# A change to a kernel

A Trainium2 kernel in raw Bass. Each change is traced through the code before it is run; then its result is given, and at the end why.

## The inputs

From the reference program:

~~~python
D_MODEL = 1024
BATCH = 1
SEQ = 512
DEPTH = 1
DEC_BATCH = 8
DEC_SEQ = 4
PAST_LEN = 512
PAGE_SIZE = 128
HEAD_DIM = 64
HEADS_PER_GROUP = 8
GROUP_WINDOWS = (128, 512, 2048)
GROUP_DILATIONS = (1, 4, 16)
N_GROUPS = 3
ATTN_HEADS = N_GROUPS * HEADS_PER_GROUP
ATTN_WIDTH = ATTN_HEADS * HEAD_DIM
ATTN_OUT_WIDTH = HEADS_PER_GROUP * HEAD_DIM
ROPE_THETA = 10000.0
CONV_DIM = D_MODEL
CONV_WIDTH = 31
N_BRANCHES = 2
IN_COLS = 3 * ATTN_WIDTH + 2 * CONV_DIM + N_BRANCHES * D_MODEL
PEER_HEADS = 8
N_KEYS = 128
N_EXPERTS = N_KEYS * N_KEYS
PEER_TOPK = 16
PEER_QDIM = 256
PEER_HALF = PEER_QDIM // 2
PEER_BLOCK = 256
RMS_EPS = 1e-6
LN_EPS = 1e-5
kernel_name = 'conformer_dilated_peer_hybrid_step'
F32 = jnp.float32
_drawn_inputs = setup_inputs
def setup_inputs(seed: int = 0) -> dict:
    key = jax.random.key(seed)
    ks = jax.random.split(key, 24)
    def nrm(k, shape, scale):
        return jax.random.normal(k, shape, F32) * scale
    lens = [min(w, PAST_LEN) for w in GROUP_WINDOWS]
    return {
        'x_prompt': nrm(ks[0], (BATCH, SEQ, D_MODEL), 1.0),
        'x_sample': nrm(ks[1], (DEC_BATCH, DEC_SEQ, D_MODEL), 1.0),
        'cache_kv_g1': nrm(ks[2], (DEPTH, DEC_BATCH, lens[0], 2, HEADS_PER_GROUP, HEAD_DIM), 1.0),
        'cache_kv_g2': nrm(ks[3], (DEPTH, DEC_BATCH, lens[1], 2, HEADS_PER_GROUP, HEAD_DIM), 1.0),
        'cache_kv_g3': nrm(ks[4], (DEPTH, DEC_BATCH, lens[2], 2, HEADS_PER_GROUP, HEAD_DIM), 1.0),
        'state_conv': nrm(ks[5], (DEPTH, DEC_BATCH, CONV_WIDTH - 1, CONV_DIM), 0.5),
        'norm1_w': 1.0 + nrm(ks[6], (DEPTH, D_MODEL), 0.02),
        'w_in': nrm(ks[7], (DEPTH, D_MODEL, IN_COLS), D_MODEL ** -0.5),
        'q_norm_w': 1.0 + nrm(ks[8], (DEPTH, HEAD_DIM), 0.02),
        'k_norm_w': 1.0 + nrm(ks[9], (DEPTH, HEAD_DIM), 0.02),
        'conv_w': nrm(ks[10], (DEPTH, CONV_WIDTH, CONV_DIM), CONV_WIDTH ** -0.5),
        'conv_b': nrm(ks[11], (DEPTH, CONV_DIM), 0.02),
        'conv_ln_g': 1.0 + nrm(ks[12], (DEPTH, CONV_DIM), 0.02),
        'conv_ln_b': nrm(ks[13], (DEPTH, CONV_DIM), 0.02),
        'w_conv_proj': nrm(ks[14], (DEPTH, CONV_DIM, D_MODEL), CONV_DIM ** -0.5),
        'w_attn_proj': nrm(ks[15], (DEPTH, ATTN_OUT_WIDTH, D_MODEL), ATTN_OUT_WIDTH ** -0.5),
        'w_out': nrm(ks[16], (DEPTH, D_MODEL, D_MODEL), D_MODEL ** -0.5),
        'norm2_w': 1.0 + nrm(ks[17], (DEPTH, D_MODEL), 0.02),
        'w_peer_q': nrm(ks[18], (DEPTH, D_MODEL, PEER_HEADS * PEER_QDIM), D_MODEL ** -0.5),
        'peer_sub_keys': nrm(ks[19], (DEPTH, PEER_HEADS, 2, N_KEYS, PEER_HALF), PEER_HALF ** -0.5),
        'expert_u': nrm(ks[20], (DEPTH, N_EXPERTS, D_MODEL), D_MODEL ** -0.5),
        'expert_v': nrm(ks[21], (DEPTH, N_EXPERTS, D_MODEL), PEER_HEADS ** -0.5),
    }
def setup_inputs(seed=0):
    import zlib
    import numpy as np
    out = dict(_drawn_inputs(seed))
    spreads = {}
    factors = {'q_norm_w': 19.938,
     'k_norm_w': 3.663,
     'conv_ln_g': 7.74,
     'conv_ln_b': 12.724,
     'norm2_w': 8.834}
    for name, (base, spread) in spreads.items():
        noise = np.random.default_rng([zlib.crc32(name.encode()), seed]).standard_normal(out[name].shape)
        drawn = base * np.exp(spread * noise) if base else spread * noise
        out[name] = __import__('jax').numpy.asarray(drawn.astype(out[name].dtype))
    for name, factor in factors.items():
        out[name] = (out[name] * factor).astype(out[name].dtype)
    return out
~~~

## The kernel

This version passes the check below. Parts that the changes do not touch are left out, as marked.

~~~python
from contextlib import ExitStack
import numpy as np
import concourse.bass as bass
from concourse import mybir
F32 = mybir.dt.float32
U32 = mybir.dt.uint32
ALU = mybir.AluOpType
ACT = mybir.ActivationFunctionType
AX = mybir.AxisListType.X
P = 128
D = 1024
DC = D // P
SEQ = 512
NT = SEQ // P
NB, NS = 8, 4
SMP = NB * NS
TOK = SEQ + SMP
PAST = 512
HD, HG, NG = 64, 8, 3
GW = HG * HD
AW = NG * GW
TAPS = 31
PAD = TAPS - 1
KEYS, TOPK, PH, HALF = 128, 16, 8, 128
# ... lines 25 to 28 left out
UPT = NT + 1
ACCW = HD + 2
C_ID, C_ONE, C_PREV, C_DIAG, C_STRIDE = 0, 128, 256, 384, 512
C_SELQ = 640
C_SELR = C_SELQ + 2 * SMP - 1
# ... lines 34 to 40 left out
def shape_constants():
# ... lines 42 to 58 left out
    half = HD // 2
    freq = (10000.0 ** (-np.arange(half, dtype=np.float64) / half)).astype(np.float32)
    m = np.arange(P)
    pos = [P * i + m for i in range(NT)] + [NT * m + i for i in range(NT)] + [PAST + m % NS]
    ang = (np.stack(pos).astype(np.float32)[:, :, None] * freq).astype(np.float64)
    trig = np.concatenate([np.cos(ang), -np.sin(ang), np.sin(ang)], axis=2).astype(np.float32)
    return c, np.ascontiguousarray(trig.transpose(1, 0, 2))
def tile_rows(i):
    return P if i < NT else SMP
# ... lines 68 to 75 stand in the diff
    NW = UNITS // UPT
    with ExitStack() as ctx:
        def sb(name, shape, dt=F32):
            return ctx.enter_context(nc.sbuf_tensor("f_" + name, shape, dt))
        def ps(name, shape):
            return ctx.enter_context(nc.psum_tensor("f_" + name, shape, F32))
        def sem(name):
            return ctx.enter_context(nc.semaphore("f_" + name))
        hT = sb("hT", [P, DC, TOK])
        wsb = sb("w", [P, 2, DC, 512])
# ... lines 86 to 97 left out
        qT = sb("qT", [P, 2, 4, SEQ])
        kT = sb("kT", [P, 2, 4, SEQ])
        vsb = sb("v", [P, 2, UPT, GW])
# ... lines 101 to 104 left out
        uT = sb("uT", [P, DC, PAD + SEQ])
        uS = sb("uS", [P, DC, NB, PAD + NS])
        sg = sb("sg", [P, 2, 512])
        gst = sb("gst", [P, 2, 512])
        vec = sb("vec", [P, DC, VEC])
        cw, cb, n1 = vec[:, :, 0:TAPS], vec[:, :, TAPS], vec[:, :, TAPS + 1]
        rows33 = gst[0:VEC, :, :].rearrange("p a b -> p (a b)")
# ... lines 112 to 129 left out
        chain = sem("chain")
        w_in = [sem("w_in0"), sem("w_in1")]
        z_ready = sem("z_ready")
# ... lines 133 to 151 left out
        sg_ready = sem("sg_ready")
        u_ready = sem("u_ready")
        g_ready = sem("g_ready")
        g_out = [sem("g_out0"), sem("g_out1")]
        cin_in = sem("cin_in")
# ... lines 157 to 191 stand in the diff
            return i == NT or (c == 1 and (g > 0 or i == NT - 1))
        def r_out_count(e):
            return 16 * sum(stored(qk_units[j]) for j in range(e % 3, e + 1, 3))
        def sub_batches(g, s):
            i, par = divmod(s, 2)
            heads = [par + 2 * j for j in range(4)]
            keys = [i - 1, i] if g == 0 and i else [i]
            return [(heads[:2], keys), (heads[2:], keys)] if g == 0 else [(heads, keys)]
# ... lines 200 to 210 stand in the diff
            eng.dma_start(xt[:, 0, :], a["x_prompt"][0, 0:P, :]).then_inc(x_in[0], 16)
            eng.dma_start(cst[:, :], a["consts"]).then_inc(small_in, 16)
            eng.dma_start(rows33[0:TAPS, :], a["conv_w"][0]).then_inc(small_in, 16)
            eng.dma_start(rows33[TAPS:TAPS + 1, :], a["conv_b"]).then_inc(small_in, 16)
            eng.dma_start(rows33[TAPS + 1:TAPS + 2, :], a["norm1_w"]).then_inc(small_in, 16)
            eng.dma_start(trig[:, :, :], trig_d).then_inc(small_in, 16)
            eng.dma_start(qkw[:, 0, :], a["q_norm_w"].to_broadcast([P, HD])).then_inc(small_in, 16)
            eng.dma_start(qkw[:, 1, :], a["k_norm_w"].to_broadcast([P, HD])).then_inc(small_in, 16)
            for i in range(1, UPT):
                if i >= 2:
                    eng.wait_ge(h_ready, i - 1)
                src = a["x_prompt"][0, P * i:P * (i + 1), :] if i < NT else a["x_sample"].rearrange("b s d -> (b s) d")
# ... lines 223 to 229 stand in the diff
                    eng.dma_start(wsb[:, m % 2, :, at:at + width], w_v[:, :, col:col + width]).then_inc(w_in[m % 2], 16)
        @block.gpsimd
        def _(eng):
            eng.memset(half_m[:, :], -0.5).then_inc(half_ready, 1)
            eng.memset(uT[:, :, 0:PAD], 0.0).then_inc(u_zero, 1)
# ... lines 235 to 239 left out
            for i in range(UPT):
                n = tile_rows(i)
                eng.wait_ge(sq_done, i + 1)
                eng.tensor_scalar(xss[0:n, 1:2], xss[0:n, 0:1], 1.0 / D, RMS_EPS, ALU.mult, ALU.add).then_inc(half_ready, 1)
                eng.wait_ge(half_ready, 2 + i)
                if i:
                    eng.wait_ge(h_ready, i)
                eng.tensor_tensor(xss[0:n, 2:3], xss[0:n, 1:2], half_m[0:n, 0:1], ALU.pow).then_inc(x_var, 1)
# ... lines 248 to 258 stand in the diff
                    eng.wait_ge(half_ready, own)
                    eng.tensor_tensor(ss[0:rows, 1, :], ss[0:rows, 1, :], half_m[0:rows, :], ALU.pow).then_inc(z_rstd, 1)
                    eng.wait_ge(z_rstd, e + 1)
                    if stored(n):
                        eng.wait_ge(r_ready, e + 1)
                        src = qkr[0:rows, e % 3, :]
                        if i < NT:
                            dst = a[f"kv{g}p"][0, 0].rearrange("t w h e -> t w (h e)")[:, 0, :]
                            dst = dst if g == 0 else order_view(dst, g, i)
                        elif c == 0:
                            dst = sc["q_smp"][g]
                        else:
# ... lines 271 to 277 stand in the diff
                        if i < NT:
                            dst = a[f"kv{g}p"][0, 0].rearrange("t w h e -> t w (h e)")[:, 1, :]
                            dst = dst if g == 0 else order_view(dst, g, i)
                        else:
                            dst = a[f"kv{g}s"][0].rearrange("b s w h e -> (b s) w (h e)")[:, 1, :]
                        eng.dma_start(dst, src).then_inc(v_out[g % 2], 16)
                    v += 1
                steps = attention_steps(n)
                if steps and steps[3] is not None:
                    g, s = steps[0], steps[3]
                    o = 8 * g + s
                    eng.wait_ge(st_ready, o + 1)
                    dst = order_view(sc["attn"][g][:, (s % 2) * 4 * ACCW:(s % 2 + 1) * 4 * ACCW], g, s // 2)
                    eng.dma_start(dst, st[:, o % 4, :, :].rearrange("p h w -> p (h w)")).then_inc(st_out[o % 4], 16)
            for t in range(GLU):
                eng.wait_ge(g_ready, t + 1)
                m, i = divmod(t, UPT)
                if i < NT:
                    eng.dma_start(sc["gates"][4 * m + i][:, 0:SEQ], gst[:, t % 2, :]).then_inc(g_out[t % 2], 16)
                else:
                    eng.dma_start(sc["gates"][4 * m:4 * m + 4][:, :, SEQ:TOK].rearrange("c p t -> p c t"),
                                  gst[:, t % 2, 0:4 * SMP].rearrange("p (c t) -> p c t", c=4)).then_inc(g_out[t % 2], 16)
            for j in range(3):
                eng.wait_ge(sc_ready, 2 * j + 2)
                if j == 0:
                    eng.dma_start(a["conv_p"][0, 0], xt[0:PAD, 0, :]).then_inc(so_out[0], 16)
                else:
                    eng.dma_start(a["conv_s"][0, 4 * j - 4:4 * j].rearrange("b r d -> (b r) d"), xt[0:4 * PAD, j % 2, :]).then_inc(so_out[j % 2], 16)
            eng.wait_ge(so_out[0], 32)
            eng.wait_ge(so_out[1], 16)
            for j in range(2):
                eng.wait_ge(g_out[j], 16 * GLU // 2)
                eng.wait_ge(v_out[j], 16 * sum(2 if g == 0 else UPT for g in range(j, NG, 2)))
            for j in range(3):
                eng.wait_ge(r_out[j], r_out_count(len(qk_units) - 3 + j))
# ... lines 313 to 315 left out
        def _(eng):
# ... lines 317 to 329 left out
            for i in range(UPT):
                n = tile_rows(i)
# ... lines 332 to 336 left out
            eng.wait_ge(hT_ready, UPT)
            t = 0
            o = 0
            for n in range(UNITS):
                m, g, c, i = unit(n)
                if i == 0:
# ... lines 343 to 349 stand in the diff
                elif i < NT:
                    col = i * P
                    for k in range(DC):
                        mm = eng.matmul(z[:, :], wsb[:, m % 2, k, col:col + P], hT[:, k, 0:SEQ], start=(k == 0), stop=(k == DC - 1))
                else:
                    for j in range(4):
                        for k in range(DC):
                            mm = eng.matmul(z[:, SMP * j:SMP * (j + 1)], wsb[:, m % 2, k, P * j:P * (j + 1)], hT[:, k, SEQ:TOK],
                                            start=(k == 0), stop=(k == DC - 1))
                mm.then_inc(z_ready, 1)
                if n - 1 in tr_units:
                    e = qk_units.index(n - 1)
# ... lines 362 to 368 left out
                steps = attention_steps(n)
                if steps:
                    ga, s_, t_, o_ = steps
# ... lines 372 to 393 left out
                    if o_ is not None:
                        if o:
                            eng.wait_ge(st_ready, o)
                        eng.wait_ge(v_ready, UPT * (ga + 1))
                        for b, (heads, keys) in enumerate(sub_batches(ga, o_)):
# ... lines 399 to 401 left out
                            for j, h in enumerate(heads):
                                at = (b * len(heads) + j) * HD
                                for x, key in enumerate(keys):
                                    mm = eng.matmul(op[:, at:at + HD], pt[:, q % 4, (j * nk + x) * P:(j * nk + x + 1) * P],
# ... lines 406 to 410 left out
            for j in range(3):
# ... lines 412 to 414 left out
                for c in range(DC):
                    src = uT[:, c, SEQ:SEQ + PAD] if j == 0 else st4[:, c, 4 * j - 4:4 * j, :].rearrange("p b r -> p (b r)")
                    mm = eng.transpose(pp[0:w, c // 4, (c % 4) * P:(c % 4 + 1) * P], src, ident)
                mm.then_inc(so_ready, 1)
        @block.scalar
        def _(eng):
            for i in range(UPT):
                n = tile_rows(i)
                eng.wait_ge(x_in[i % 2], 16 * (i // 2 + 1))
                if i:
                    eng.wait_ge(h_ready, i)
                eng.activation(squares[0:n, :], xt[0:n, i % 2, :], ACT.Square, accum_out=xss[0:n, 0:1]).then_inc(sq_done, 1)
            t = e = 0
# ... lines 428 to 441 stand in the diff
                            eng.wait_ge(u_ready, 3 * k)
                        eng.activation(sg[:, i, :], zp[n % 2][:, :], ACT.Sigmoid).then_inc(z_free_a, 1)
                    elif i == NT:
# ... lines 445 to 452 stand in the diff
                        eng.wait_ge(g_out[k % 2], 16 * (k // 2))
                        eng.wait_ge(g_ready, k - 1)
                    eng.activation(gst[:, k % 2, 0:w], zp[n % 2][:, 0:w], ACT.Sigmoid).then_inc(g_ready, 1)
                    eng.wait_ge(g_ready, k + 1)
                    eng.sem_inc(z_free_a, 1)
                if n - 1 in tr_units:
                    gt, ct, it = unit(n - 1)[1:]
# ... lines 460 to 465 left out
                steps = attention_steps(n)
                if steps:
                    ga, s_, t_, o_ = steps
# ... lines 469 to 494 left out
        def _(eng):
            count = {"chain": 0}
            def link(ins):
                count["chain"] += 1
                ins.then_inc(chain, 1)
                eng.wait_ge(chain, count["chain"])
# ... lines 501 to 510 left out
            for j in range(2):
                eng.wait_ge(cp_ready, j + 1)
                for c2 in range(2):
                    src = pp[:, c2, :].rearrange("p (c x) -> p c x", c=4)[:, :, 0:4 * PAD]
                    for c in range(4):
                        ins = eng.tensor_copy(uS[:, 4 * c2 + c, 4 * j:4 * j + 4, 0:PAD], src[:, c, :].rearrange("p (b r) -> p b r", b=4))
# ... lines 517 to 527 left out
            for i in range(UPT):
                n = tile_rows(i)
# ... lines 530 to 534 left out
                at = P * i
                for b in range(2):
                    ins = eng.tensor_tensor(hT[:, 4 * b:4 * b + 4, at:at + n], pp[:, b, :].rearrange("p (c x) -> p c x", c=4)[:, :, 0:n],
                                            n1[:, 4 * b:4 * b + 4].unsqueeze(2).to_broadcast([P, 4, n]), ALU.mult)
                    if b:
# ... lines 540 to 552 stand in the diff
                    eng.wait_ge(z_rstd, e + 1)
                    fv += 1
                    signal(eng.tensor_tensor(qn[0:rows, :].rearrange("p (h d) -> p h d", h=HG), z[0:rows, :].rearrange("p (h d) -> p h d", h=HG),
                                             ss[0:rows, 1, :].unsqueeze(2).to_broadcast([rows, HG, HD]), ALU.mult), z_free_v, fv)
                    x = qn[0:rows, :].rearrange("p (h w d) -> p h w d", h=HG, w=2)
                    y = t2[0:rows, :].rearrange("p (h w d) -> p h w d", h=HG, w=2)
                    link(eng.tensor_tensor(t1[0:rows, :].rearrange("p (h d) -> p h d", h=HG), qn[0:rows, :].rearrange("p (h d) -> p h d", h=HG),
                                           rc[0:rows, c, table, :].unsqueeze(1).to_broadcast([rows, HG, HD]), ALU.mult))
                    for w in range(2):
                        link(eng.tensor_tensor(y[:, :, w, :], x[:, :, 1 - w, :],
                                               rs[0:rows, c, table, 32 * w:32 * w + 32].unsqueeze(1).to_broadcast([rows, HG, 32]), ALU.mult))
                    if e >= 3:
                        eng.wait_ge(tr_ready, sum(j in tr_units for j in qk_units[:e - 2]))
                        if r_out_count(e - 3):
# ... lines 567 to 573 stand in the diff
                    v += 1
                    ins = eng.tensor_copy(vsb[0:rows, g % 2, i, :], z[0:rows, :])
# ... lines 576 to 583 stand in the diff
                        u += 1
                        signal(eng.tensor_tensor(uT[:, ch, PAD:PAD + SEQ], z[:, :], sg[:, i - 2, :], ALU.mult), u_ready, u)
                        fv += 1
                        eng.sem_inc(z_free_v, 1)
                    elif i == NT:
                        eng.wait_ge(sg_ready, k + 1)
                        u += 1
                        for ch in range(2):
                            ins = eng.tensor_tensor(uS[:, 2 * k + ch, :, PAD:PAD + NS], z[:, (2 + ch) * SMP:(3 + ch) * SMP].rearrange("p (b s) -> p b s", b=NB),
                                                    sg[:, 0, ch * SMP:(ch + 1) * SMP].rearrange("p (b s) -> p b s", b=NB), ALU.mult)
                            if ch == 0:
                                link(ins)
# ... lines 596 to 601 stand in the diff
                    if s_ is not None:
                        for b, (heads, keys) in enumerate(sub_batches(ga, s_)):
                            q = sub_no[ga, s_, b]
                            so = 8 * ga + s_
                            nh, w = len(heads), P * len(keys)
# ... lines 607 to 613 left out
                            link(eng.scalar_tensor_tensor(out=sv, in0=ap_[q % 2][:, 0:nh * w].rearrange("p (h k) -> p h k", h=nh), scalar=QK_SCALE,
                                                          in1=mask.unsqueeze(1).to_broadcast([P, nh, w]), op0=ALU.mult, op1=ALU.add))
# ... lines 616 to 622 left out
                        o += 1
            eng.wait_ge(z_ready, UNITS)
            for c in range(DC):
                ins = eng.tensor_copy(st4[:, c, :, :], uS[:, c, :, NS:NS + PAD])
                if c == DC - 1:
# ... lines 628 to 649 stand in the diff
            return ctx.enter_context(nc.sbuf_tensor("s_" + name, shape, dt))
        def sem(name):
            return ctx.enter_context(nc.semaphore("s_" + name))
        k1 = sb("k1", [P, 2, GW])
        k2 = sb("k2", [P, 2, NS, GW])
# ... lines 655 to 665 left out
        S3 = sb("S3", [P, HG, NB])
# ... lines 667 to 682 left out
        chain = sem("chain")
# ... lines 684 to 694 left out
        def cache(g, b, w):
            rows = a[f"cache_kv_g{g + 1}"][0, b].rearrange("l w h e -> l w (h e)")[:, w, :]
            if g == 1:
                return rows.rearrange("(m r) x -> m r x", r=NS)
            if g == 2:
                return rows.rearrange("(m r) x -> m r x", r=16)[:, 0:NS, :]
            return rows
        block = ctx.enter_context(nc.Block())
        @block.sync
        def _(eng):
            for b in range(NB):
# ... lines 706 to 711 left out
                qrow = [sc["q_smp"][g][NS * b:NS * (b + 1), :] for g in range(NG)]
# ... lines 713 to 715 left out
            for b in range(NB):
# ... lines 717 to 724 left out
        def _(eng):
# ... lines 726 to 732 left out
            for g in range(NG):
                eng.dma_start(qn[:, g, :], sc["q_smp"][g]).then_inc(new_in, 16)
            for b in range(NB):
# ... lines 736 to 741 left out
            for b in range(NB):
# ... lines 743 to 751 left out
        def _(eng):
            count = [0]
            def link(ins):
                count[0] += 1
                ins.then_inc(chain, 1)
                eng.wait_ge(chain, count[0])
# ... lines 758 to 762 left out
            for b in range(NB):
# ... lines 764 to 766 left out
                link(eng.tensor_reduce(S[:, 0, :, NS * b:NS * (b + 1)].rearrange("p h s -> p s h"), by_head(pr1[:, 0, :, :]), AX, ALU.add))
                link(eng.tensor_tensor(pr3[:, 0, :], k3[:, s, :], q3[:, s, :], ALU.mult))
                link(eng.tensor_reduce(S3[:, :, b], pr3[:, 0, :].rearrange("p (h e) -> p h e", h=HG), AX, ALU.add))
                eng.wait_ge(pk_ready, b + 1)
                signal(eng.tensor_reduce(S[:, 1, :, NS * b:NS * (b + 1)].rearrange("p h s -> p s h"), by_head(pr2[:, s, :, :]), AX, ALU.add), k_used, b + 1)
            hb = [S[:, g, :, :].rearrange("p h (b s) -> p (h b) s", s=NS) for g in range(NG)]
            def rowmask(at, rows=HG * NB):
                return cst[:, at:at + NS].unsqueeze(1).to_broadcast([P, rows, NS])
            link(eng.scalar_tensor_tensor(out=hb[0], in0=hb[0], scalar=QK_SCALE, in1=rowmask(C_NEW1), op0=ALU.mult, op1=ALU.add))
            link(eng.tensor_scalar(S[:, 1, :, :], S[:, 1, :, :], QK_SCALE, None, ALU.mult))
            link(eng.tensor_tensor(hb[2], S3[:, :, :].rearrange("p h b -> p (h b)").unsqueeze(2).to_broadcast([P, HG * NB, NS]), rowmask(C_KEEP), ALU.mult))
            signal(eng.scalar_tensor_tensor(out=hb[2], in0=hb[2], scalar=QK_SCALE, in1=rowmask(C_DROP), op0=ALU.mult, op1=ALU.add), S_ready, 1)
# ... lines 779 to 781 left out
            link(eng.tensor_reduce(N[:, :, :], by_head(pn[:, :, :]), AX, ALU.add))
            link(eng.tensor_scalar(N[:, NS:6, :], N[:, NS:6, :], QK_SCALE, None, ALU.mult))
            link(eng.scalar_tensor_tensor(out=N[:, 0:NS, :], in0=N[:, 0:NS, :], scalar=QK_SCALE,
                                          in1=cst[0:SMP, C_BACK:C_BACK + NS].unsqueeze(2).to_broadcast([SMP, NS, HG]), op0=ALU.mult, op1=ALU.add))
# ... lines 786 to 796 left out
            link(eng.tensor_reduce(mx[:, :], R[:, :, :], AX, ALU.add))
            link(eng.tensor_reduce(den[:, 0, :], mx[:, :].rearrange("p (g h) -> p h g", g=NG), AX, ALU.add))
            link(eng.tensor_reduce(den[:, 1, :], N[:, :, :].rearrange("p d h -> p h d"), AX, ALU.add))
            link(eng.tensor_tensor(den[:, 0, :], den[:, 0, :], den[:, 1, :], ALU.add))
# ... lines 801 to 804 left out
            for b in range(NB):
# ... lines 806 to 809 left out
                link(eng.tensor_reduce(pw[:, s, :], PT[:, 2 * HG:3 * HG, NS * b:NS * (b + 1)], AX, ALU.add))
# ... lines 811 to 818 left out
            for d in range(1, 6):
                link(eng.tensor_tensor(pn[:, 0, :], pn[:, 0, :], pn[:, d, :], ALU.add))
            eng.wait_ge(v_sum, NB)
            link(eng.tensor_tensor(pn[:, 0, :], pn[:, 0, :], acc[0:SMP, :], ALU.add))
# ... lines 823 to 830 left out
        def _(eng):
# ... lines 832 to 839 left out
            for b in range(NB):
# ... lines 841 to 843 left out
                for t in range(NS):
                    at = C_SELQ + SMP - 1 - (NS * b + t)
                    for x, pr in enumerate((pr1, pr2)):
                        eng.matmul(acc[0:SMP, :], cst[:, at:at + SMP], pr[:, s, t, :], start=(b == 0 and t == 0 and x == 0), stop=False)
                at = C_SELR + (SMP - NS) - NS * b
                eng.matmul(acc[0:SMP, :], cst[:, at:at + SMP], pr3[:, s, :], start=False, stop=(b == NB - 1)).then_inc(v_sum, 1)
def mix(nc, a, sc, cst, yT, hs):
    HC = 2 * PH
    with ExitStack() as ctx:
        def sb(name, shape, dt=F32, c=ctx):
            return c.enter_context(nc.sbuf_tensor("m_" + name, shape, dt))
        def sem(name):
            return ctx.enter_context(nc.semaphore("m_" + name))
        wcp = sb("wcp", [P, DC, D])
        wap = sb("wap", [P, 4, D])
        wo = sb("wo", [P, DC, D])
# ... lines 860 to 862 left out
        cw = sb("cw", [P, NG, HG])
        ho = sb("ho", [P, GW])
        tmp = sb("tmp", [P, GW])
        hoT = sb("hoT", [P, 4, TOK])
        stat = sb("stat", [P, 2, TOK])
        sqy = sb("sqy", [P, 2, TOK])
        gt = sb("gt", [P, 2, 2, TOK])
        mT = sb("mT", [P, DC, TOK])
        vec = sb("vec", [P, 3, DC])
        x1 = sb("x1", [P, D])
        h2 = sb("h2", [P, D])
        rms = sb("rms", [P, 4])
        h2T = yT
        sk = sb("sk", [P, HC, HALF])
        skT = sb("skT", [P, HC, KEYS])
        qp = sb("qp", [P, 2, TOK])
        scs = sb("scs", [P, 2, UPT, KEYS])
        bank = [ctx.enter_context(nc.psum_tensor(f"m_b{i}", [P, 512], F32)) for i in range(8)]
        w_in = sem("w_in")
# ... lines 882 to 884 left out
        chain = sem("chain")
# ... lines 886 to 924 left out
        def _(eng):
            with nc.allow_non_contiguous_dma("short rows of small inputs"):
# ... lines 927 to 929 left out
            for i in range(NT):
                if i:
                    eng.wait_ge(ag_used, i)
                for g in range(NG):
                    eng.dma_start(ag[:, g, :, :].rearrange("p h w -> p (h w)"), sc["attn"][g][P * i:P * (i + 1), :]).then_inc(ag_in, 16)
                if i == 0:
                    eng.dma_start(wcp[:, :, :], a["w_conv_proj"][0].rearrange("(k p) c -> p k c", p=P)).then_inc(w_in, 16)
                    eng.dma_start(wap[:, :, :], a["w_attn_proj"][0].rearrange("(k p) c -> p k c", p=P)).then_inc(w_in, 16)
                    eng.dma_start(sk[:, :, :], a["peer_sub_keys"][0].rearrange("h t k c -> k (h t) c")).then_inc(sk_in, 16)
                    eng.dma_start(wo[:, :, :], a["w_out"][0].rearrange("(k p) c -> p k c", p=P)).then_inc(wo_in, 16)
            for c in range(DC):
                if c >= 2:
                    eng.wait_ge(mix_ready, c - 1)
                for w in range(2):
                    eng.dma_start(gt[:, c % 2, w, :], sc["gates"][DC * w + c]).then_inc(g_in[c % 2], 16)
            for i in range(UPT):
                n = tile_rows(i)
                if i:
                    eng.wait_ge(x1_out, 32 * i)
                src = a["x_prompt"][0, P * i:P * (i + 1), :] if i < NT else a["x_sample"].rearrange("b s d -> (b s) d")
                eng.dma_start(x1[0:n, :], src).then_inc(x_in, 16)
# ... lines 951 to 958 left out
        def _(eng):
# ... lines 960 to 962 left out
            eng.tensor_tensor(stat[:, 1, :], stat[:, 1, :], rms[:, 3:4].to_broadcast([P, TOK]), ALU.pow).then_inc(rstd_ready, 1)
            for i in range(UPT):
                n = tile_rows(i)
                eng.wait_ge(x1_sq, i + 1)
                eng.tensor_scalar(rms[0:n, 1:2], rms[0:n, 0:1], 1.0 / D, RMS_EPS, ALU.mult, ALU.add).then_inc(half_ready, 1)
# ... lines 968 to 970 left out
                at = P * i
                eng.dma_start(sc["x1"][at:at + n, :], x1[0:n, :]).then_inc(x1_out, 16)
                eng.wait_ge(h2T_ready, i + 1)
                eng.dma_start(sc["h2"][at:at + n, :], h2[0:n, :]).then_inc(x1_out, 16)
                eng.wait_ge(x1_out, 32 * (i + 1))
            for j in range(HC):
                eng.wait_ge(sc_ready, j + 1)
                for i in range(UPT):
                    n = tile_rows(i)
                    eng.dma_start(sc["scores"][P * i:P * i + n, KEYS * j:KEYS * (j + 1)], scs[0:n, j % 2, i, :]).then_inc(sc_out[j % 2], 16)
            for j in range(2):
                eng.wait_ge(sc_out[j], 16 * UPT * HC // 2)
        @block.tensor
        def _(eng):
            ident = cst[:, C_ID:C_ID + P]
            for i in range(UPT):
                n = tile_rows(i)
                src = ho if i < NT else hs
# ... lines 989 to 992 left out
                for c in range(4):
                    mm = eng.transpose(bank[0][:, P * c:P * c + n], src[0:n, P * c:P * (c + 1)], cst[0:n, C_ID:C_ID + n])
# ... lines 995 to 1001 left out
            for k in range(DC):
                eng.matmul(bank[2][:, :], ones, yT[:, k, 0:SEQ], start=(k == 0), stop=(k == DC - 1))
            for k in range(DC):
                mm = eng.matmul(bank[3][:, 0:SMP], ones, yT[:, k, SEQ:TOK], start=(k == 0), stop=(k == DC - 1))
            mm.then_inc(sum_ready, 1)
            eng.wait_ge(d_ready, 1)
            for k in range(DC):
                eng.wait_ge(sq_ready, k + 1)
                eng.matmul(bank[2][:, :], ones, sqy[:, k % 2, 0:SEQ], start=(k == 0), stop=(k == DC - 1))
                eng.matmul(bank[3][:, 0:SMP], ones, sqy[:, k % 2, SEQ:TOK], start=(k == 0), stop=(k == DC - 1)).then_inc(sq_used, 1)
            eng.wait_ge(w_in, 32)
            eng.wait_ge(hoT_ready, UPT)
            eng.wait_ge(skT_ready, 1)
            eng.wait_ge(var_ready, 1)
            for c in range(DC):
# ... lines 1017 to 1019 left out
                for k in range(4):
                    w = wap[:, k, P * c:P * (c + 1)]
                    eng.matmul(ba[:, :], w, hoT[:, k, 0:SEQ], start=(k == 0), stop=(k == 3))
                for k in range(4):
                    w = wap[:, k, P * c:P * (c + 1)]
                    eng.matmul(bs[:, SMP:2 * SMP], w, hoT[:, k, SEQ:TOK], start=(k == 0), stop=(k == 3))
                if c == 0:
                    eng.wait_ge(y_ready, DC)
                for k in range(DC):
                    eng.matmul(bc[:, :], wcp[:, k, P * c:P * (c + 1)], yT[:, k, 0:SEQ], start=(k == 0), stop=(k == DC - 1))
                for k in range(DC):
                    mm = eng.matmul(bs[:, 0:SMP], wcp[:, k, P * c:P * (c + 1)], yT[:, k, SEQ:TOK], start=(k == 0), stop=(k == DC - 1))
# ... lines 1032 to 1034 left out
            def out_proj(i):
                n = tile_rows(i)
# ... lines 1037 to 1043 left out
            for i in range(UPT):
                n = tile_rows(i)
                if i + 1 < UPT:
# ... lines 1047 to 1053 left out
            eng.wait_ge(h2T_ready, UPT)
            def query(j):
# ... lines 1056 to 1060 left out
                for k in range(DC):
                    eng.matmul(bm[:, :], wq[:, (j // 4) % 2, k, P * (j % 4):P * (j % 4 + 1)], h2T[:, k, 0:SEQ], start=(k == 0), stop=(k == DC - 1))
                for k in range(DC):
                    mm = eng.matmul(bs[:, 0:SMP], wq[:, (j // 4) % 2, k, P * (j % 4):P * (j % 4 + 1)], h2T[:, k, SEQ:TOK], start=(k == 0), stop=(k == DC - 1))
                mm.then_inc(q_ready, 1)
            query(0)
            for j in range(HC):
# ... lines 1068 to 1072 left out
                for i in range(UPT):
                    n = tile_rows(i)
# ... lines 1075 to 1078 left out
        def _(eng):
            for i in range(NT):
                eng.wait_ge(c_max, i + 1)
                eng.activation(cw[:, :, :], cw[:, :, :], ACT.Exp).then_inc(c_exp, 1)
            for k in range(DC):
# ... lines 1084 to 1086 left out
                eng.activation(sqy[:, k % 2, :], yT[:, k, :], ACT.Square).then_inc(sq_ready, 1)
            eng.wait_ge(vec_in, 48)
            for k in range(DC):
                eng.wait_ge(yn_ready, k + 1)
                eng.activation(yT[:, k, :], yT[:, k, :], ACT.Silu, scale=vec[:, 0, k:k + 1], bias=vec[:, 1, k:k + 1]).then_inc(y_ready, 1)
            for i in range(UPT):
                n = tile_rows(i)
# ... lines 1094 to 1098 left out
            for j in range(HC):
# ... lines 1100 to 1102 left out
                eng.activation(qp[:, j % 2, 0:SEQ], bank[2 * (j % 2)][:, :], ACT.Copy)
                eng.activation(qp[:, j % 2, SEQ:TOK], bank[2 * (j % 2) + 1][:, 0:SMP], ACT.Copy).then_inc(qs_ready, 1)
        @block.vector
        def _(eng):
            count = [0]
            def link(ins):
                count[0] += 1
                ins.then_inc(chain, 1)
                eng.wait_ge(chain, count[0])
# ... lines 1112 to 1114 left out
            for i in range(NT):
# ... lines 1116 to 1120 left out
                for g in range(NG):
                    ins = eng.tensor_tensor(cw[:, g, :], mxs[g], cg[:, 0, :], ALU.subtract)
# ... lines 1123 to 1127 left out
                for g in range(NG):
                    link(eng.tensor_tensor(cg[:, 1 + g, :], cw[:, g, :], dns[g], ALU.mult))
                link(eng.tensor_tensor(cg[:, 1, :], cg[:, 1, :], cg[:, 2, :], ALU.add))
                link(eng.tensor_tensor(cg[:, 1, :], cg[:, 1, :], cg[:, 3, :], ALU.add))
# ... lines 1132 to 1136 left out
                for g in range(NG):
                    link(eng.tensor_tensor(cg[:, 5 + g, :], cw[:, g, :], cg[:, 4, :], ALU.mult))
# ... lines 1139 to 1141 left out
                    if g:
                        ins = eng.tensor_tensor(ho[:, :], ho[:, :], tmp[:, :], ALU.add)
# ... lines 1144 to 1150 left out
            eng.wait_ge(hp_ready, UPT)
            signal(eng.tensor_copy(hoT[:, :, SEQ:TOK], bank[0][:, :].rearrange("p (c t) -> p c t", c=4)[:, :, 0:SMP]), hoT_ready, UPT)
# ... lines 1153 to 1160 left out
            link(eng.tensor_scalar(stat[:, 0, 0:SEQ], bank[2][:, :], 1.0 / D, None, ALU.mult))
            link(eng.tensor_scalar(stat[:, 0, SEQ:TOK], bank[3][:, 0:SMP], 1.0 / D, None, ALU.mult))
            for k in range(DC):
                eng.tensor_tensor(yT[:, k, :], yT[:, k, :], stat[:, 0, :], ALU.subtract).then_inc(d_ready, 1)
            eng.wait_ge(d_ready, DC)
            eng.wait_ge(sq_used, DC)
            link(eng.tensor_scalar(stat[:, 1, 0:SEQ], bank[2][:, :], 1.0 / D, LN_EPS, ALU.mult, ALU.add))
            signal(eng.tensor_scalar(stat[:, 1, SEQ:TOK], bank[3][:, 0:SMP], 1.0 / D, LN_EPS, ALU.mult, ALU.add), var_ready, 1)
            eng.wait_ge(rstd_ready, 1)
            for k in range(DC):
                eng.tensor_tensor(yT[:, k, :], yT[:, k, :], stat[:, 1, :], ALU.mult).then_inc(yn_ready, 1)
            for c in range(DC):
# ... lines 1173 to 1175 left out
                link(eng.tensor_tensor(gt[:, c % 2, 0, 0:SEQ], gt[:, c % 2, 0, 0:SEQ], bc[:, :], ALU.mult))
# ... lines 1177 to 1200 left out
            for j in range(HC):
                eng.wait_ge(s_ready, j + 1)
                if j >= 2:
                    eng.wait_ge(sc_out[j % 2], 16 * UPT * (j // 2))
                link(eng.tensor_copy(scs[:, j % 2, 0:NT, :], bank[4 + 2 * (j % 2)][:, :].rearrange("p (i k) -> p i k", i=NT)))
                signal(eng.tensor_copy(scs[0:SMP, j % 2, NT, :], bank[5 + 2 * (j % 2)][0:SMP, 0:KEYS]), sc_ready, j + 1)
def peer(nc, a, sc, cst):
# ... lines 1208 to 1211 left out
    with ExitStack() as ctx:
        def sb(name, shape, dt=F32):
            return ctx.enter_context(nc.sbuf_tensor("p_" + name, shape, dt))
        def sem(name):
            return ctx.enter_context(nc.semaphore("p_" + name))
# ... lines 1217 to 1252 left out
        chain = sem("chain")
# ... lines 1254 to 1269 left out
        def _(eng):
            for i in range(UPT):
                n, s, at = tile_rows(i), i % 2, P * i
                if i >= 2:
                    eng.wait_ge(idx_ready, PH * (i - 1))
                eng.dma_start(sco[0:n, s, :], sc["scores"][at:at + n, :]).then_inc(sc_in[s], 16)
                if i == 0:
                    eng.dma_start(w2[:, :], a["norm2_w"].to_broadcast([P, D])).then_inc(w2_in, 16)
# ... lines 1278 to 1281 left out
                if i < NT:
                    eng.dma_start(y[:, s, :], sc["x1"][at:at + n, :]).then_inc(y_in[s], 16)
                    eng.dma_start(h2[:, s, :], sc["h2"][at:at + n, :]).then_inc(y_in[s], 16)
                else:
                    eng.wait_ge(y4_zero, 1)
                    eng.dma_start(y[0:n, s, :], sc["x1"][at:at + n, :]).then_inc(y_in[s], 16)
                    for r in range(4):
                        eng.dma_start(h2[n * r:n * (r + 1), s, :], sc["h2"][at:at + n, :]).then_inc(y_in[s], 16)
            eng.wait_ge(idx_ready, PH * UPT)
            for r in range(4):
                for dst, src in ((idx4, idx), (gw4, gw)):
                    eng.dma_start(dst[SMP * r:SMP * (r + 1), :], src[0:SMP, NT % 2, 32 * r:32 * (r + 1)]).then_inc(quad_in, 16)
# ... lines 1294 to 1300 left out
        def _(eng):
            for t in range(STEPS):
# ... lines 1303 to 1312 left out
                col = idx[:, tile % 2, k:k + 1] if tile < NT else idx4[:, k:k + 1]
                eng.indirect_dma_start(ring[:, t % RING, :], None, a["expert_uv"], bass.IndirectOffsetOnAxis(col, 0)).then_inc(row_in[t % RING], 16)
# ... lines 1315 to 1336 left out
        def _(eng):
            count = [0]
            def link(ins):
                count[0] += 1
                ins.then_inc(chain, 1)
                eng.wait_ge(chain, count[0])
# ... lines 1343 to 1351 left out
            def retrieve(i, h):
# ... lines 1353 to 1355 left out
                for p in range(2):
                    at = (2 * h + p) * KEYS
# ... lines 1358 to 1381 left out
            def add_v(t):
# ... lines 1383 to 1386 left out
                eng.scalar_tensor_tensor(out=y[:, s, :], in0=ring[:, t % RING, D:2 * D], scalar=wgt[:, t % 4:t % 4 + 1], in1=y[:, s, :],
                                         op0=ALU.mult, op1=ALU.add).then_inc(v_used, 1)
# ... lines 1389 to 1391 left out
            for t in range(STEPS):
# ... lines 1393 to 1397 left out
                eng.tensor_tensor_reduce(u, u, h2[:, tile % 2, :], 1.0, 0.0, ALU.mult, ALU.add, dots[:, t % 4:t % 4 + 1]).then_inc(dot_ready, 1)
# ... lines 1399 to 1418 left out
def program(nc, a):
    def scratch(name, shape):
        return nc.dram_tensor("x_" + name, shape, F32, kind="Internal").ap()
    sc = {"attn": [scratch(f"attn{g}", [SEQ, HG * ACCW]) for g in range(NG)],
# ... lines 1423 to 1425 left out
    with ExitStack() as ctx:
        cst = ctx.enter_context(nc.sbuf_tensor("cst", [P, C_W], F32))
        with ExitStack() as inner:
            yT = inner.enter_context(nc.sbuf_tensor("yT", [P, DC, TOK], F32))
            hs = inner.enter_context(nc.sbuf_tensor("hs", [SMP, GW], F32))
# ... lines 1431 to 1446 left out
~~~

## The check

Each version is built for the chip and then run in the instruction-level simulator with its race detector on. The run must end, and the outputs must be finite and agree with the reference within bounds. A version can fail by a data race, a semaphore race, a deadlock, NaN or inf, wrong values, a read of memory that it has not written, or a refusal by the build. The simulator fills memory that was never written with NaN and refuses most reads of bytes that still belong to an earlier tile. The race detector takes semaphore waits and drains, with what follows from them, as order. Queue order serves between TensorE's matmuls and transposes, except in the row-tile case below; on another engine it does not order a compute instruction's write after an earlier compute instruction's read, whatever the distance. It also counts as data races, when nothing orders them, two engines on one PSUM bank and 32-partition quadrant, reads included; two matmuls from different row tiles of one tiling mode into one bank and quadrant; and two Pool instructions in which different Q7 cores both read or both write the same 16 partitions, the cores being counted from each operand's start partition. A wait on an engine's compute instruction covers its earlier compute instructions. Most reads of SBUF or PSUM bytes last written under another tensor's name are refused, padding included.

## Change 1, to the kernel above

~~~diff
--- before.py
+++ after.py
@@ -68,8 +68,9 @@
 def order_view(rows, g, i):
     return rows[P * i:P * (i + 1)] if g == 0 else rows.rearrange("(m r) x -> r m x", r=NT)[i]
 def front(nc, a, sc, cst, yT, trig_d):
+    GLU = 4 * UPT
     QKV = NG * 3 * UPT
-    GLU = 4 * UPT
+    Q0, G0 = GLU, GLU + QKV
     UNITS = QKV + 2 * GLU
     SMALL = 7
     VEC = TAPS + 2
@@ -157,35 +158,34 @@
         cp_ready = sem("cp_ready")
         cs_ready = sem("cs_ready")
         u_zero = sem("u_zero")
+        conv_done = sem("conv_done")
         so_ready = sem("so_ready")
         sc_ready = sem("sc_ready")
         so_out = [sem("so_out0"), sem("so_out1")]
         st4 = hT[:, :, 0:NB * PAD].rearrange("p c (b r) -> p c b r", b=NB)
         w_v = a["w_in"][0].rearrange("(k p) c -> p k c", p=P)
         def w_cols(m):
-            if m < 9:
-                g, c = divmod(m, 3)
+            if m < 4:
+                base = 3 * AW + 256 * m
+                return [(base + D, 256, 0), (base, 256, 256)]
+            if m < 13:
+                g, c = divmod(m - 4, 3)
                 return [(c * AW + g * GW, 512, 0)]
-            if m < 13:
-                base = 3 * AW + 256 * (m - 9)
-                return [(base + D, 256, 0), (base, 256, 256)]
             return [(3 * AW + 2 * D + 512 * (m - 13), 512, 0)]
         def w_count(m):
             return 16 * sum(len(w_cols(j)) for j in range(m % 2, m + 1, 2))
         def unit(n):
             m, i = divmod(n, UPT)
-            return m, m // 3, m % 3, i
+            return m, (m - 4) // 3, (m - 4) % 3, i
         def freed_by_scalar(n):
-            if n < QKV:
-                return False
-            if n < QKV + GLU:
-                return (n - QKV) % UPT in (0, 1)
-            return True
+            if n < Q0:
+                return n % UPT in (0, 1)
+            return n >= G0
         def wait_bank(eng, n):
             if n >= 2:
                 k = sum(freed_by_scalar(j) == freed_by_scalar(n - 2) for j in range(n - 1))
                 eng.wait_ge(z_free_a if freed_by_scalar(n - 2) else z_free_v, k)
-        qk_units = [n for n in range(QKV) if unit(n)[2] < 2]
+        qk_units = [n for n in range(Q0, G0) if unit(n)[2] < 2]
         tr_units = [n for n in qk_units if unit(n)[3] < NT]
         def stored(n):
             m, g, c, i = unit(n)
@@ -200,11 +200,15 @@
         subs = [(g, s, b) for g in range(NG) for s in range(8) for b in range(len(sub_batches(g, s)))]
         sub_no = {k: q for q, k in enumerate(subs)}
         def attention_steps(n):
-            g = n // 15 - 1
+            g = (n - Q0) // 15 - 1
             if g < 0 or g >= NG:
                 return None
-            s = n - 15 * (g + 1)
+            s = n - Q0 - 15 * (g + 1)
             return g, (s if s < 8 else None), (s - 1 if 1 <= s < 9 else None), (s - 2 if 2 <= s < 10 else None)
+        CONV = 2 * DC * TAPS
+        CONV_AT = [0 if n < 2 * UPT else min(CONV // 2, CONV * (n - 2 * UPT) // 70) if n < Q0 else CONV * (n - 2 * UPT) // 70
+                   for n in range(UNITS)]
+        CONV_AT = [min(x, CONV) for x in CONV_AT]
         block = ctx.enter_context(nc.Block())
         @block.sync
         def _(eng):
@@ -223,7 +227,8 @@
                 eng.dma_start(xt[0:tile_rows(i), i % 2, :], src).then_inc(x_in[i % 2], 16)
                 if i == 1:
                     for j in range(2):
-                        eng.dma_start(wsb[:, j, :, :], w_v[:, :, w_cols(j)[0][0]:w_cols(j)[0][0] + 512]).then_inc(w_in[j], 16)
+                        for col, width, at in w_cols(j):
+                            eng.dma_start(wsb[:, j, :, at:at + width], w_v[:, :, col:col + width]).then_inc(w_in[j], 16)
             for m in range(2, NW):
                 eng.wait_ge(z_ready, UPT * (m - 1))
                 for col, width, at in w_cols(m):
@@ -248,11 +253,11 @@
                 eng.wait_ge(x_var, i + 1)
             own = 1 + UPT
             e = v = 0
-            for n in range(QKV + 10):
-                if n < QKV:
+            for n in range(Q0, G0 + 10):
+                if n < G0:
                     m, g, c, i = unit(n)
                     rows = tile_rows(i)
-                if n < QKV and c < 2:
+                if n < G0 and c < 2:
                     eng.wait_ge(z_ss, e + 1)
                     eng.tensor_scalar(ss[0:rows, 1, :], ss[0:rows, 0, :], 1.0 / HD, RMS_EPS, ALU.mult, ALU.add).then_inc(half_ready, 1)
                     own += 1
@@ -271,7 +276,7 @@
                             dst = a[f"kv{g}s"][0].rearrange("b s w h e -> (b s) w (h e)")[:, 0, :]
                         eng.dma_start(dst, src).then_inc(r_out[e % 3], 16)
                     e += 1
-                elif n < QKV:
+                elif n < G0:
                     if g > 0 or i >= NT - 1:
                         eng.wait_ge(v_ready, v + 1)
                         src = vsb[0:rows, g % 2, i, :]
@@ -343,7 +348,7 @@
                     eng.wait_ge(w_in[m % 2], w_count(m))
                 wait_bank(eng, n)
                 z = zp[n % 2]
-                if n < QKV:
+                if Q0 <= n < G0:
                     for k in range(DC):
                         tok = hT[:, k, SEQ:TOK] if i == NT else hT[:, k, P * i:P * (i + 1)] if g == 0 else hT[:, k, i:SEQ:NT]
                         mm = eng.matmul(z[0:tile_rows(i), :], tok, wsb[:, m % 2, k, :], start=(k == 0), stop=(k == DC - 1))
@@ -428,14 +433,14 @@
             for n in range(UNITS):
                 m, g, c, i = unit(n)
                 rows = tile_rows(i)
-                if n < QKV and c < 2:
+                if Q0 <= n < G0 and c < 2:
                     eng.wait_ge(z_ready, n + 1)
                     if e:
                         eng.wait_ge(z_ss, e)
                     eng.activation(sq[0:rows, :], zp[n % 2][0:rows, :], ACT.Square).then_inc(z_sq, 1)
                     e += 1
-                elif QKV <= n < QKV + GLU:
-                    k = (n - QKV) // UPT
+                elif n < Q0:
+                    k = n // UPT
                     if i < 2:
                         eng.wait_ge(z_ready, n + 1)
                         if k:
@@ -445,8 +450,8 @@
                         eng.wait_ge(z_ready, n + 1)
                         eng.wait_ge(u_ready, 3 * k + 2)
                         eng.activation(sg[:, 0, 0:2 * SMP], zp[n % 2][:, 0:2 * SMP], ACT.Sigmoid).then_inc(sg_ready, 1)
-                elif n >= QKV + GLU:
-                    k = n - QKV - GLU
+                elif n >= G0:
+                    k = n - G0
                     w = 512 if i < NT else 4 * SMP
                     eng.wait_ge(z_ready, n + 1)
                     if k >= 2:
@@ -540,13 +545,32 @@
                         signal(ins, hT_ready, i + 1)
                     else:
                         link(ins)
+            done = [0]
+            def conv_upto(last):
+                for step in range(done[0], last):
+                    half, rest = divmod(step, 8 * TAPS)
+                    tap, (c, smp) = rest // 8, divmod(rest % 8, 2)
+                    c += 4 * half
+                    if smp:
+                        out, src = yT[:, c, SEQ:TOK].rearrange("p (b s) -> p b s", b=NB), uS[:, c, :, tap:tap + NS]
+                    else:
+                        out, src = yT[:, c, 0:SEQ], uT[:, c, tap:tap + SEQ]
+                    if tap:
+                        eng.wait_ge(conv_done, step - 7)
+                        ins = eng.scalar_tensor_tensor(out=out, in0=src, scalar=cw[:, c, tap:tap + 1], in1=out, op0=ALU.mult, op1=ALU.add)
+                    else:
+                        ins = eng.tensor_scalar(out, src, cw[:, c, 0:1], cb[:, c:c + 1], ALU.mult, ALU.add)
+                    ins.then_inc(conv_done, 1)
+                done[0] = max(done[0], last)
+            eng.wait_ge(u_zero, 1)
             e = v = u = o = fv = 0
-            for n in range(QKV + GLU):
+            for n in range(UNITS):
                 m, g, c, i = unit(n)
                 rows = tile_rows(i)
                 z = zp[n % 2]
-                eng.wait_ge(z_ready, n + 1)
-                if n < QKV and c < 2:
+                if n < G0:
+                    eng.wait_ge(z_ready, n + 1)
+                if Q0 <= n < G0 and c < 2:
                     table = 8 if i == NT else i if g == 0 else NT + i
                     eng.wait_ge(z_sq, e + 1)
                     signal(eng.tensor_reduce(ss[0:rows, 0, :], sq[0:rows, :].rearrange("p (h d) -> p h d", h=HG), AX, ALU.add), z_ss, e + 1)
@@ -567,7 +591,7 @@
                             eng.wait_ge(r_out[e % 3], r_out_count(e - 3))
                     e += 1
                     signal(eng.tensor_tensor(qkr[0:rows, (e - 1) % 3, :], t1[0:rows, :], t2[0:rows, :], ALU.add), r_ready, e)
-                elif n < QKV:
+                elif Q0 <= n < G0:
                     if g >= 2:
                         eng.wait_ge(o_ready, 8 * (g - 1))
                         eng.wait_ge(v_out[g % 2], 16 * 2)
@@ -576,8 +600,8 @@
                     signal(ins, v_ready, v)
                     fv += 1
                     eng.sem_inc(z_free_v, 1)
-                else:
-                    k = (n - QKV) // UPT
+                elif n < Q0:
+                    k = n // UPT
                     if i in (2, 3):
                         ch = 2 * k + i - 2
                         eng.wait_ge(z_free_a, 2 * k + i - 1)
@@ -596,6 +620,7 @@
                         signal(ins, u_ready, u)
                         fv += 1
                         eng.sem_inc(z_free_v, 1)
+                conv_upto(CONV_AT[n])
                 steps = attention_steps(n)
                 if steps:
                     ga, s_, t_, o_ = steps
@@ -628,22 +653,7 @@
                     signal(ins, u_ready, u + 1)
                 else:
                     link(ins)
-            eng.wait_ge(u_zero, 1)
-            base = count["chain"]
-            steps = 0
-            for c0 in range(0, DC, 4):
-                for tap in range(TAPS):
-                    for c in range(c0, c0 + 4):
-                        for out, src in ((yT[:, c, 0:SEQ], uT[:, c, tap:tap + SEQ]),
-                                         (yT[:, c, SEQ:TOK].rearrange("p (b s) -> p b s", b=NB), uS[:, c, :, tap:tap + NS])):
-                            if tap:
-                                eng.wait_ge(chain, base + steps - 7)
-                                ins = eng.scalar_tensor_tensor(out=out, in0=src, scalar=cw[:, c, tap:tap + 1], in1=out, op0=ALU.mult, op1=ALU.add)
-                            else:
-                                ins = eng.tensor_scalar(out, src, cw[:, c, 0:1], cb[:, c:c + 1], ALU.mult, ALU.add)
-                            ins.then_inc(chain, 1)
-                            steps += 1
-            eng.wait_ge(chain, base + steps)
+            eng.wait_ge(conv_done, CONV)
 def sample_attention(nc, a, sc, cst, hs):
     with ExitStack() as ctx:
         def sb(name, shape, dt=F32):
~~~

### Trace

1. Hunks in diff order.
- Constants: `GLU` = 20 moves up; QKV = 45, `Q0` = 20, `G0` = 65, UNITS = 85.
- Helpers: semaphore `conv_done`; `w_cols`, `unit`, `freed_by_scalar` and `qk_units` are renumbered: GLU is m 0..3, QKV m 4..12, gates m 13..16.
- `attention_steps` is offset by Q0; `CONV`/`CONV_AT` are new.
- Sync: the first two `wsb` loads follow `w_cols`, on `w_in`.
- Gpsimd: its loop becomes `range(Q0, G0 + 10)`, with two bounds changed.
- Tensor: branch bound, PSUM `zp`.
- Scalar: three branch bounds, over `sq`, `sg`, `gst`.
- Vector: `conv_upto` is added, the loop runs over all UNITS, bounds change; reads `uT`, `uS`, `cw`, `cb`, writes `yT`.
- The old convolution block and its `chain` waits go; `eng.wait_ge(conv_done, CONV)` stands in.

2. Weight loads. `w_cols(0)` gives (3*AW+1024, 256, 0) and (3*AW, 256, 256), so slot 0 receives two DMAs, 32 increments, and `w_count(0)` = 16*2 = 32. `w_count(2)` = 64, `w_count(4)` = 80 (one 512-column load). Both sides derive from the same lists. The m = 2 load waits `z_ready` ≥ 5, after the five units of m = 0. The gate half sits at columns 0..255 (i = 0, 1), the value half at 256..511 (i = 2, 3). This closes.

3. Bank handover. Do the counts still agree with the new order? Units 0, 1 are freed by `z_free_a` (1, 2) and units 2, 3, 4 by `z_free_v` (1, 2, 3). `wait_bank` at n = 2 counts j in {0}: `z_free_a` ≥ 1. At n = 4 it counts unit 2: `z_free_v` ≥ 1. At n = 22 the owner of unit 20 is vector; there are 12 vector-freed GLU units plus unit 20, so 13. The vector's `fv` is 12 after GLU and 13 at unit 20. At n = 67 unit 65 is owned by scalar: 8 + 1 = 9. The counts agree.

4. GLU at the front. Scalar k = 0 writes `sg[:, 0, :]` and `sg[:, 1, :]`; vector i = 2 waits `z_free_a` ≥ 1, i = 3 waits ≥ 2. Scalar i = 4 waits `u_ready` ≥ 2 before rewriting `sg[:, 0, ...]`; k = 1 waits `u_ready` ≥ 3. Vector i = 4 waits `sg_ready` ≥ k+1. Nothing here needs gpsimd beyond start-up. Whether `sg` or `yT` lends its bytes to start-up buffers rests on omitted lines 112 to 129, so nothing is claimed of it.

5. Convolution schedule. CONV = 496. n = 10 gives 0, n = 11 gives 7, n = 19 gives 63, n = 20 gives 70, n = 45 gives 248, n = 80 gives 496. Does a step read an unfinished channel? Steps 0..247 use channels 0..3, from GLU groups k = 0, 1 (units 0..9). The first steps come at n = 11. Steps from 248 come after n = 45, past all of GLU. The `u_ready` values are passed to `signal`, whose body is omitted. `u_zero` is waited on before the loop.

6. Dependence inside the convolution. Step 8 (tap 1, c = 0, prompt) reads what step 0 wrote to `yT` and waits `conv_done` ≥ 1. Step 255 (half 1, tap 0) needs no predecessor. Step 256 waits ≥ 249, thus step 248 is finished. The final wait is 496, equal to the number of increments. `conv_done` has its own name, so `link` still counts only its own increments. The distance of eight holds.

7. `attention_steps`. g = 0 covers n = 35..49, g = 1 covers 50..64, g = 2 covers 65..79. K and V of g = 2 are units 55..64, so the data precede the scores. For g = 2 the output step `o_` runs at n = 67..74, and gpsimd's `range(20, 75)` covers it. Before the change that group's steps were at 45..54, inside GLU units, while gate units began at 65. Now the last group's steps run inside the gate units 65..74. Does the gate path rely on gpsimd having left its unit loop?

8. Gate path. Scalar, for gate unit k = n - 65: `if k >= 2:` then `eng.wait_ge(g_out[k % 2], 16 * (k // 2))`. At n = 67, k = 2, this is `g_out[0]` ≥ 16. The only incrementers are the gpsimd gate stores, for gate 0 `eng.dma_start(sc["gates"]..., gst[:, t % 2, :]).then_inc(g_out[t % 2], 16)`, in `for t in range(GLU)`. That loop stands after the whole `for n in range(Q0, G0 + 10)` loop on the same queue.

9. What gpsimd needs to leave its loop. At n = 67..74 `steps[3]` is 0..7 with g = 2, so o = 16..23, and each pass executes `eng.wait_ge(st_ready, o + 1)`: 17 at n = 67, 19 at n = 69, 24 at n = 74. It must see `st_ready` = 24 before it can store gate 0.

10. Can `st_ready` reach 24 while scalar stands at n = 67? Tensor at n = 69 calls `wait_bank`: unit 67 is freed by scalar, and the count of scalar-freed units through 67 is 8 + 3 = 11, so it waits `z_free_a` ≥ 11. The third gate increment is scalar's `eng.sem_inc(z_free_a, 1)` after the unit 67 activation, which sits behind the `g_out[0]` wait. With scalar stopped, `z_free_a` stays at 10. Tensor's attention block for n = 69 comes after that unit's matmuls, so the output matmuls for `o_` = 2..7 are never issued.

11. Could `st_ready` still climb some other way? The instruction that increments it is in an omitted line. But tensor's own `if o: eng.wait_ge(st_ready, o)` before each output product shows one `st_ready` per output step, and the staged `st` rows are that step's result out of `op`. At most the steps for o = 0..17 are issued, so `st_ready` stops at 18 or below, and gpsimd's wait for 19 at n = 69 cannot be met.

12. The cycle: scalar at unit 67 waits for gate 0's store; gpsimd waits for the `st` blocks of the last group; tensor at unit 69 waits for scalar to free unit 67. Timing does not matter, since every link is program order on one queue or a semaphore with a single source. In the old numbering gpsimd's last iteration (n = 54) needed nothing from the gate units, so the stores were reachable.

13. Remaining places. Vector skips `z_ready` for n ≥ 65 and has no gate branch; `eng.wait_ge(z_ready, UNITS)` afterwards still guards the `st4` writes over `hT`. On gpsimd `if n < G0 and c < 2` keeps stale `c` values harmless. Tensor's `Q0 <= n < G0` sends GLU and gates to the same branches as before.

14. Weighing. No earlier race or wrong value was found on the printed lines: weights, bank counts, `sg` reuse and the convolution chain check out, apart from possible aliases in omitted lines. The scalar, gpsimd and tensor cycle is met on every schedule near unit 67. The forecast is a hang.

Verdict before the run: it deadlocks (chance of passing: 3 in 100).

### Result

The version deadlocked.

~~~text
DeadlockException: Deadlock detected!
simulate(): machine quiescent with 5 timeline(s) still parked — deadlock:
  Core 0: ACT waits for PL, PL waits for DVE, DVE waits for PE, PE waits for ACT.
  Core 0: ACT is stuck at I-2581 (EventSemaphore, just before kernel.py:460): f_g_out0 (Sem141) is 0 and must be >= 16. PL I-393 (DMACopy, kernel.py:301) would add 16, but comes 7 instructions after I-379, where PL is stuck; 9 more instructions would add to it.
  Core 0: PL is stuck at I-379 (DMACopy, kernel.py:296): f_st_ready (Sem133) is 17 and must be >= 18. DVE I-4609 (TensorCopy, kernel.py:647) would add 1, but comes 1 instruction after I-4608, where DVE is stuck; 6 more instructions would add to it.
  Core 0: DVE is stuck at I-4608 (EventSemaphore, just before kernel.py:647): f_o_ready (Sem132) is 17 and must be >= 18. PE I-1839 (Matmult, kernel.py:410) would add 1, but comes 9 instructions after I-1828, where PE is stuck; 6 more instructions would add to it.
  Core 0: PE is stuck at I-1828 (EventSemaphore, just before kernel.py:397): f_e_ready (Sem129) is 26 and must be >= 27. ACT I-2592 (Activation, kernel.py:489) would add 1, but comes 10 instructions after I-2581, where ACT is stuck; 5 more instructions would add to it.
  Core 0: SP is stuck at I-100 (DMACopy, kernel.py:235): f_z_ready (Sem112) is 69 and must be >= 70. PE I-1872 (Matmult, kernel.py:362) would add 1, but comes 41 instructions after I-1828, where PE is stuck; 15 more instructions would add to it.
~~~

## Trying a fix

Step 12 of the trace already found this cycle. In the message, ACT holds at `f_g_out0` 0 of 16, PL at `f_st_ready` 17 of 18, DVE at `f_o_ready` 17 of 18, and PE at `f_e_ready` 26 of 27. Gate stores must interleave with PL's `st` stores.

~~~diff
--- before.py
+++ after.py
@@ -252,4 +252,12 @@
                 eng.tensor_tensor(xss[0:n, 2:3], xss[0:n, 1:2], half_m[0:n, 0:1], ALU.pow).then_inc(x_var, 1)
                 eng.wait_ge(x_var, i + 1)
+            def store_gate(t):
+                eng.wait_ge(g_ready, t + 1)
+                gm, gi = divmod(t, UPT)
+                if gi < NT:
+                    eng.dma_start(sc["gates"][4 * gm + gi][:, 0:SEQ], gst[:, t % 2, :]).then_inc(g_out[t % 2], 16)
+                else:
+                    eng.dma_start(sc["gates"][4 * gm:4 * gm + 4][:, :, SEQ:TOK].rearrange("c p t -> p c t"),
+                                  gst[:, t % 2, 0:4 * SMP].rearrange("p (c t) -> p c t", c=4)).then_inc(g_out[t % 2], 16)
             own = 1 + UPT
             e = v = 0
@@ -295,12 +303,8 @@
                     dst = order_view(sc["attn"][g][:, (s % 2) * 4 * ACCW:(s % 2 + 1) * 4 * ACCW], g, s // 2)
                     eng.dma_start(dst, st[:, o % 4, :, :].rearrange("p h w -> p (h w)")).then_inc(st_out[o % 4], 16)
-            for t in range(GLU):
-                eng.wait_ge(g_ready, t + 1)
-                m, i = divmod(t, UPT)
-                if i < NT:
-                    eng.dma_start(sc["gates"][4 * m + i][:, 0:SEQ], gst[:, t % 2, :]).then_inc(g_out[t % 2], 16)
-                else:
-                    eng.dma_start(sc["gates"][4 * m:4 * m + 4][:, :, SEQ:TOK].rearrange("c p t -> p c t"),
-                                  gst[:, t % 2, 0:4 * SMP].rearrange("p (c t) -> p c t", c=4)).then_inc(g_out[t % 2], 16)
+                if n >= G0:
+                    store_gate(n - G0)
+            for t in range(10, GLU):
+                store_gate(t)
             for j in range(3):
                 eng.wait_ge(sc_ready, 2 * j + 2)
~~~

Before PL waits for the `st` block at unit n, it has stored gates through unit n - 1, so scalar can pass units n and n + 1 and supply tensor. Ten gates go out inside the loop and ten after it; each `g_out` still ends at 160. The remaining risk is what the deadlock hid: early writes to `yT` or `sg` over an alias in omitted lines, or an omitted count. That risk is moderate, so a pass is more likely than not. Chance of passing: 80 in 100.

The patched version passed the check.

The run confirms that the patched version finishes, agrees with the reference and raises no race; it was not run on a chip. It cures the fault and keeps the whole change. Nothing of the change is given up. The new order puts the `st` stores of units 67 to 74 behind the gate stores of the units before them, each with its `g_ready` wait. "Step 12 of the trace already found this cycle" is too generous for one link: the step has tensor waiting on unit 67's bank, whereas PE was parked on `f_e_ready`.

## Why change 1 failed

The rule that decides comes from the code: each engine's stream stops at its unmet wait, and here each missing increment stands behind another stopped wait. ACT at unit 67 needs gate 0's store, which PL has behind its `st_ready` wait at n = 68. PL needs DVE's copy, DVE needs PE's output product, and PE needs the activation that raises `e_ready`, which ACT has behind its own wait. The two gpsimd loops stood in the same order in the passing kernel. What protected them was the numbering: the last group's steps ran at n = 45..54, before the first gate unit, 65. A chip would hang too.

The trace in hindsight. Steps 8 and 9 decided it: the `g_out[0]` wait against stores placed behind the whole gpsimd loop. Step 10 parks PE wrongly: "Tensor at n = 69 calls `wait_bank`". PE stopped earlier, after unit 68's matmuls (`z_ready` 69), on `e_ready`. Its "`o_` = 2..7 are never issued" omits `o_` = 1 (o = 17). Step 11's bound of 18 holds; gpsimd stopped one wait sooner than the one it names, at the wait for 18, n = 68. Step 12 repeats "tensor at unit 69 waits for scalar to free unit 67". Steps 12 and 14 leave DVE out of the cycle, where it stands between gpsimd and tensor. Step 11 could not see the line that increments `st_ready`; the message shows it to be a DVE copy. Step 1 miscounts gpsimd's changed bounds: besides the loop range, three conditions changed (`if n < G0`, `if n < G0 and c < 2`, `elif n < G0`), not two; the forecast does not rest on it. Step 4's doubt about aliased start-up buffers is settled, for this check, by the patched version passing.

To carry over. When a reorder makes two phases overlap, check on every queue that serves both whether one phase's buffer-freeing stores stand behind a loop that waits on the other phase. Follow the attention block of each unit as well as its bank wait to find where each engine parks.
